# A change to a kernel

A Trainium2 kernel in Tile. Each change is traced through the code before it is run; then its result is given, and at the end why.

## The inputs

From the reference program:

~~~python
D_MODEL = 2048
BATCH = 1
SEQ = 1024
DEPTH = 1
CTX_LEN = 256
GRID_W = 64
N_DIR = 2
D_MIX = D_MODEL
SSD_WIDTH = D_MIX // 2
GDN_WIDTH = D_MIX - SSD_WIDTH
SSD_HEAD_DIM = 64
SSD_HEADS = SSD_WIDTH // SSD_HEAD_DIM
SSD_GROUPS = 2
SSD_HEADS_PER_GROUP = SSD_HEADS // SSD_GROUPS
SSD_STATE = 128
SSD_CONV_DIM = SSD_WIDTH + 2 * SSD_GROUPS * SSD_STATE
GDN_HEAD_DIM = 128
GDN_HEADS = GDN_WIDTH // GDN_HEAD_DIM
GDN_CONV_DIM = 3 * GDN_WIDTH
CONV_K = 5
CHUNK = 128
EPS = 1e-6
OFF_XBC = D_MIX
OFF_DT = OFF_XBC + SSD_CONV_DIM
OFF_QKV = OFF_DT + N_DIR * SSD_HEADS
OFF_BETA = OFF_QKV + GDN_CONV_DIM
OFF_ALPHA = OFF_BETA + N_DIR * GDN_HEADS
IN_DIM = OFF_ALPHA + N_DIR * GDN_HEADS
kernel_name = 'hybrid_ssd_gdn_prefix_dit'
_drawn_inputs = setup_inputs
def setup_inputs(seed: int = 0) -> dict:
    key = jax.random.key(seed)
    ks = jax.random.split(key, 20)
    f32 = jnp.float32
    def nrm(k, shape, s):
        return jax.random.normal(k, shape, f32) * s
    return {
        'x': nrm(ks[0], (BATCH, SEQ, D_MODEL), 1.0),
        'c': nrm(ks[1], (BATCH, D_MODEL), 1.0),
        'ctx': nrm(ks[2], (BATCH, CTX_LEN, D_MODEL), 1.0),
        'c_ctx': nrm(ks[3], (D_MODEL,), 1.0),
        'w_ada': nrm(ks[4], (DEPTH, D_MODEL, 3 * D_MODEL), 0.5 * D_MODEL ** -0.5),
        'b_ada': nrm(ks[5], (DEPTH, 3 * D_MODEL), 0.01),
        'pre_norm_w': 1.0 + nrm(ks[6], (DEPTH, D_MODEL), 0.05),
        'post_norm_w': 1.0 + nrm(ks[7], (DEPTH, D_MODEL), 0.05),
        'w_in': nrm(ks[8], (DEPTH, D_MODEL, IN_DIM), D_MODEL ** -0.5),
        'conv_ssd_w': nrm(ks[9], (DEPTH, CONV_K, SSD_CONV_DIM), CONV_K ** -0.5),
        'conv_ssd_b': nrm(ks[10], (DEPTH, SSD_CONV_DIM), 0.02),
        'conv_gdn_w': nrm(ks[11], (DEPTH, CONV_K, GDN_CONV_DIM), CONV_K ** -0.5),
        'ssd_a_log': jnp.log(jax.random.uniform(ks[12], (DEPTH, N_DIR, SSD_HEADS), f32, 1.0, 16.0)),
        'ssd_dt_bias': _dt_bias_init(ks[13], (DEPTH, N_DIR, SSD_HEADS)),
        'ssd_d': 1.0 + nrm(ks[14], (DEPTH, SSD_HEADS), 0.1),
        'ssd_norm_w': 1.0 + nrm(ks[15], (DEPTH, SSD_WIDTH), 0.05),
        'gdn_a_log': jnp.log(jax.random.uniform(ks[16], (DEPTH, N_DIR, GDN_HEADS), f32, 1.0, 16.0)),
        'gdn_dt_bias': _dt_bias_init(ks[17], (DEPTH, N_DIR, GDN_HEADS)),
        'gdn_norm_w': 1.0 + nrm(ks[18], (DEPTH, GDN_HEAD_DIM), 0.05),
        'w_out': nrm(ks[19], (DEPTH, D_MIX, D_MODEL), D_MIX ** -0.5),
    }
def setup_inputs(seed=0):
    import zlib
    import numpy as np
    out = dict(_drawn_inputs(seed))
    spreads = {}
    factors = {'ctx': 5.364,
     'c_ctx': 7.95,
     'b_ada': 4.902,
     'post_norm_w': 3.73,
     'conv_ssd_b': 7.994,
     'ssd_d': 4.766,
     'ssd_norm_w': 4.248,
     'gdn_norm_w': 7.333}
    for name, (base, spread) in spreads.items():
        noise = np.random.default_rng([zlib.crc32(name.encode()), seed]).standard_normal(out[name].shape)
        drawn = base * np.exp(spread * noise) if base else spread * noise
        out[name] = jnp.asarray(drawn.astype(out[name].dtype))
    for name, factor in factors.items():
        out[name] = (out[name] * factor).astype(out[name].dtype)
    return out
~~~

## The kernel

This version passes the check below. Parts that the changes do not touch are left out, as marked.

~~~python
from contextlib import ExitStack
import concourse.bass as bass
import concourse.tile as tile
from concourse import mybir
from concourse._compat import with_exitstack
F32 = mybir.dt.float32
F32R = mybir.dt.float32r
F16 = mybir.dt.float16
I32 = mybir.dt.int32
AF = mybir.ActivationFunctionType
ALU = mybir.AluOpType
P = 128
DM = 2048
KB = DM // P
KH = KB // 2
NL = 1024
NC = 256
T = NL + NC
NCH = T // P
NLC = NL // P
ROW = 64
EPS = 1e-6
NEG = -1.0e30
TOP = 2.0 ** 14
EXP_BITS = 0x7F800000
OFF_XBC = 2048
OFF_DT = 3584
OFF_QKV = 3616
OFF_BETA = 6688
class Layer:
    def __init__(self, ctx, tc, a, out):
        self.ctx, self.tc, self.nc, self.a, self.out = ctx, tc, tc.nc, a, out
        self.pool = lambda name, bufs=1, **kw: ctx.enter_context(tc.tile_pool(name=name, bufs=bufs, **kw))
        self.const = self.pool("const")
        self.psum = self.pool("psum", bufs=8, space=bass.MemoryType.PSUM)
        self.dram = self.pool("dram", space=bass.MemoryType.DRAM)
        self.ncopy = 0
    def ps(self, tag="m", bufs=6):
        return self.psum.tile([P, 512], F32, tag=tag, name="ps_" + tag, bufs=bufs)
    def psd(self):
        return self.ps("d", 2)
    def c(self, shape, name):
        return self.const.tile(shape, F32, tag=name, name=name)
    def transpose(self, out, in_):
        n = in_.shape[0]
        self.nc.tensor.transpose(out=out, in_=in_, identity=self.ident[:n, :n])
    def constants(self):
        nc = self.nc
        self.ident = self.c([P, P], "ident")
        self.ones = self.c([P, P], "ones")
        self.mask = self.st.tile([P, 2, P], F32, tag="mask", name="mask", bufs=1)
        self.mneg = self.c([P, 2, P], "mneg")
        nc.gpsimd.memset(self.ones, 1.0)
        nc.gpsimd.memset(self.ident, 0.0)
        nc.gpsimd.affine_select(out=self.ident, in_=self.ident, compare_op=ALU.not_equal, fill=1.0,
                                base=0, pattern=[[-1, P]], channel_multiplier=1)
        nc.gpsimd.memset(self.mneg, 0.0)
        for d, s in ((0, 1), (1, -1)):
            nc.gpsimd.affine_select(out=self.mask[:, d], in_=self.ones, compare_op=ALU.is_ge, fill=0.0,
                                    base=0, pattern=[[s, P]], channel_multiplier=-s)
            nc.gpsimd.affine_select(out=self.mneg[:, d], in_=self.mneg[:, d], compare_op=ALU.is_ge, fill=NEG,
                                    base=0, pattern=[[s, P]], channel_multiplier=-s)
        self.mhalf = self.c([P, 1], "mhalf")
        nc.gpsimd.memset(self.mhalf, -0.5)
        self.ysq = self.c([P, 9], "ysq")
        self.mone = self.c([P, 1], "mone")
        nc.gpsimd.memset(self.mone, -1.0)
        self.phalf = self.c([P, 1], "phalf")
        nc.gpsimd.memset(self.phalf, 0.5)
    def pow_(self, out, in_, e):
        n = in_.shape[-1]
        self.nc.gpsimd.tensor_tensor(out=out, in0=in_, in1=e.to_broadcast([P, n]), op=ALU.pow)
    def scale_of(self, pool, ssq, n=1):
        nc = self.nc
        pn = self.ps()
        for i in range(n):
            nc.tensor.matmul(out=pn[:, 0:1], lhsT=self.ones, rhs=ssq[:, i:i + 1], start=(i == 0), stop=(i == n - 1))
        t = pool.tile([P, 1], F32, tag="scl", name="scl", bufs=6)
        nc.vector.tensor_scalar(out=t, in0=pn[:, 0:1], scalar1=1e-30, scalar2=1e30, op0=ALU.max, op1=ALU.min)
        self.pow_(t, t, self.mhalf)
        nc.vector.tensor_scalar(out=t, in0=t, scalar1=TOP, scalar2=None, op0=ALU.mult)
        ti = t.bitcast(I32)
        nc.vector.tensor_scalar(out=ti, in0=ti, scalar1=EXP_BITS, scalar2=None, op0=ALU.bitwise_and)
        return t
    def inverse_of(self, pool, a, b):
        t = pool.tile([P, 1], F32, tag="inv", name="inv", bufs=6)
        self.nc.vector.tensor_tensor(out=t, in0=a, in1=b, op=ALU.mult)
        self.pow_(t, t, self.mone)
        return t
    def params(self):
        nc, a = self.nc, self.a
        ld = self.ctx_start.enter_context(self.tc.tile_pool(name="ld", bufs=1))
        r1 = ld.tile([112, P], F32, tag="r1", name="r1")
        r2 = ld.tile([81, P], F32, tag="r2", name="r2")
        r3 = ld.tile([120, P], F32, tag="r3", name="r3")
        rd = ld.tile([8, 2], F32, tag="rd", name="rd")
        rd2 = ld.tile([8, 2, 64], F32, tag="rd2", name="rd2")
        q = nc.sync.dma_start
        q(out=r1[0:16], in_=a["c"].rearrange("o (k p) -> (o k) p", p=P))
        q(out=r1[16:32], in_=a["c_ctx"].rearrange("(k p) -> k p", p=P))
        q(out=r1[32:80], in_=a["b_ada"].rearrange("o (k p) -> (o k) p", p=P))
        q(out=r1[80:96], in_=a["pre_norm_w"].rearrange("o (k p) -> (o k) p", p=P))
        q(out=r1[96:112], in_=a["post_norm_w"].rearrange("o (k p) -> (o k) p", p=P))
        q(out=r2[0:60], in_=a["conv_ssd_w"].rearrange("o t (k p) -> (o t k) p", p=P))
        q(out=r2[60:72], in_=a["conv_ssd_b"].rearrange("o (k p) -> (o k) p", p=P))
        q(out=r2[72:80], in_=a["ssd_norm_w"].rearrange("o (k p) -> (o k) p", p=P))
        q(out=r2[80:81], in_=a["gdn_norm_w"])
        q(out=r3, in_=a["conv_gdn_w"].rearrange("o t (k p) -> (o t k) p", p=P))
        q(out=rd, in_=a["ssd_d"].rearrange("o (b h) -> (o b) h", h=2))
        tn = ld.tile([32, P], F32, tag="tn", name="tn")
        nc.scalar.activation(out=tn, in_=r1[0:32], func=AF.Tanh, scale=0.5)
        nc.vector.scalar_tensor_tensor(out=tn, in0=tn, scalar=1.0, in1=r1[0:32], op0=ALU.add, op1=ALU.mult)
        nc.vector.tensor_scalar(out=r1[0:32], in0=tn, scalar1=0.5, scalar2=None, op0=ALU.mult)
        nc.vector.tensor_copy(out=rd2, in_=rd.unsqueeze(2).to_broadcast([8, 2, 64]))
        pt = self.ps()
        self.transpose(pt[:, 0:112], r1)
        self.transpose(pt[:, 112:193], r2)
        self.transpose(pt[:, 193:313], r3)
        self.transpose(pt[:, 313:321], rd2.rearrange("p a b -> p (a b)"))
        cols = self.c([P, 321], "cols")
        nc.vector.tensor_copy(out=cols, in_=pt[:, 0:321])
        cc = cols[:, 0:32].rearrange("p (j k) -> p k j", j=2)
        self.c4 = c4 = self.const.tile([P, KB, 4], F32R, tag="c4", name="c4")
        nc.vector.tensor_copy(out=c4[:, :, 0:2], in_=cc)
        nc.vector.tensor_tensor(out=c4[:, :, 2:4], in0=cc, in1=c4[:, :, 0:2].bitcast(F32), op=ALU.subtract)
        self.cw = ld.tile([P, KB, P], F32R, tag="cw", name="cw")
        nc.gpsimd.memset(self.cw.bitcast(F32), 0.0)
        nc.vector.tensor_copy(out=self.cw[:, :, 0:4], in_=c4.bitcast(F32))
        self.b_ada = cols[:, 32:80]
        self.pre_w = cols[:, 80:96]
        self.post_w = cols[:, 96:112]
        self.ssd_nw = cols[:, 184:192]
        self.gdn_nw = cols[:, 192:193]
        self.ssd_d = cols[:, 313:321]
        self.cw_ssd = self.c([P, 60], "cw_ssd")
        self.cb_ssd = self.c([P, 12], "cb_ssd")
        self.cw_gdn = self.c([P, 120], "cw_gdn")
        nc.vector.tensor_scalar(out=self.cw_ssd, in0=cols[:, 112:172], scalar1=0.5, scalar2=None, op0=ALU.mult)
        nc.vector.tensor_scalar(out=self.cb_ssd, in0=cols[:, 172:184], scalar1=0.5, scalar2=None, op0=ALU.mult)
        nc.vector.tensor_scalar(out=self.cw_gdn, in0=cols[:, 193:313], scalar1=0.5, scalar2=None, op0=ALU.mult)
    def start(self):
        nc, a = self.nc, self.a
        ld = self.st
        self.params()
        xs = ExitStack()
        xp = xs.enter_context(self.tc.tile_pool(name="xp", bufs=2))
        U = self.U = self.utp.tile([P, KB, T], F32, tag="u", name="u")
        U16 = U.bitcast(F16)
        self.u16 = [[U16[:, k, i * T:(i + 1) * T] for k in range(KB)] for i in range(2)]
        self.x_tiles(xp)
        self.sh = ld.tile([P, KB, 2], F32, tag="sh", name="sh", bufs=1)
        self.sc = ld.tile([P, KB, 2], F32, tag="sc", name="sc", bufs=1)
        zb = [8, 9, 10]
        wt = {m: self.w_raw(m * P, spare=(i > 0)) for i, m in enumerate(zb)}
        pz = {(m, h): self.psd() if i == 0 else self.ps() for i, m in enumerate(zb) for h in range(2)}
        for j2 in range(KB // 2):
            self.ada_block(ld, j2)
            for j in (2 * j2, 2 * j2 + 1):
                for m in zb:
                    for h in range(2):
                        nc.tensor.matmul(out=pz[m, h], lhsT=wt[m][j // KH][:, j % KH], rhs=U[:, j, h * 512:h * 512 + 512],
                                         start=(j == 0), stop=(j == KB - 1))
        for m in zb:
            for h in range(2):
                self.z_evac(m, h, pz[m, h], None)
        self.u_split(xp)
        xs.close()
    def u_split(self, ld):
        nc = self.nc
        ssq = ld.tile([P, 2], F32, tag="ssq", name="ssq", bufs=1)
        jk = ld.tile([P, KB * 2], F32, tag="jk", name="jk")
        for i, (src, f) in enumerate(((self.sc, (2.0 * DM) ** 0.5), (self.sh, 2.0 ** 0.5))):
            nc.scalar.activation(out=jk, in_=src.rearrange("p k s -> p (k s)"), func=AF.Square, scale=f * 1.01,
                                 accum_out=ssq[:, i:i + 1])
        self.us = self.c([P, 1], "us")
        nc.vector.tensor_copy(out=self.us, in_=self.scale_of(ld, ssq, 2))
        for k in range(KB):
            t = ld.tile([P, T], F32, tag="ut", name="ut", bufs=2)
            nc.vector.tensor_scalar(out=t, in0=self.U[:, k], scalar1=self.us, scalar2=None, op0=ALU.mult)
            nc.scalar.copy(out=self.u16[0][k], in_=t)
            nc.vector.tensor_tensor(out=self.u16[1][k], in0=t, in1=self.u16[0][k], op=ALU.subtract)
    def x_tiles(self, ld):
        nc, a = self.nc, self.a
        for t in range(NCH):
            src = a["x"][0, t * P:(t + 1) * P, :] if t < NLC else a["ctx"][0, (t - NLC) * P:(t - NLC + 1) * P, :]
            x = ld.tile([P, DM], F32, tag="x", name="x")
            nc.sync.dma_start(out=x, in_=src)
            ss = ld.tile([P, 4], F32, tag="ss", name="ss")
            r = ld.tile([P, 1], F32, tag="rx", name="rx")
            for g in range(4):
                jk = ld.tile([P, 512], F32, tag="jx", name="jx", bufs=1)
                nc.scalar.activation(out=jk, in_=x[:, g * 512:g * 512 + 512], func=AF.Square, accum_out=ss[:, g:g + 1])
            nc.vector.tensor_reduce(out=r, in_=ss, axis=mybir.AxisListType.X, op=ALU.add)
            nc.vector.tensor_scalar(out=r, in0=r, scalar1=1.0 / DM, scalar2=EPS, op0=ALU.mult, op1=ALU.add)
            self.pow_(r, r, self.mhalf)
            nc.vector.tensor_scalar(out=x, in0=x, scalar1=r, scalar2=None, op0=ALU.mult)
            for g in range(4):
                pt = self.ps()
                for i in range(4):
                    k = 4 * g + i
                    self.transpose(pt[:, i * P:(i + 1) * P], x[:, k * P:(k + 1) * P])
                o = self.U[:, 4 * g:4 * g + 4, t * P:(t + 1) * P]
                (nc.scalar.copy if g % 2 else nc.vector.tensor_copy)(out=o, in_=pt.rearrange("p (k t) -> p k t", t=P))
    def ada_cols(self, ld, col, n, lhsT, ps):
        nc = self.nc
        KQ = 4
        for kh in range(KB // KQ):
            w = ld.tile([P, KQ, n], F32, tag="wa", name="wa", bufs=3)
            nc.sync.dma_start(out=w, in_=self.a["w_ada"][0, kh * KQ * P:(kh + 1) * KQ * P, col:col + n]
                              .rearrange("(k p) n -> p k n", p=P))
            hi = ld.tile([P, KQ, n], F32R, tag="wah", name="wah", bufs=2)
            lo = ld.tile([P, KQ, n], F32R, tag="wal", name="wal", bufs=2)
            nc.scalar.copy(out=hi, in_=w)
            nc.vector.tensor_tensor(out=lo, in0=w, in1=hi.bitcast(F32), op=ALU.subtract)
            for k in range(KQ):
                for i, v in enumerate((hi, lo)):
                    for l in lhsT:
                        nc.tensor.matmul(out=ps[:, 0:n], lhsT=l(kh * KQ + k), rhs=v[:, k],
                                         start=(kh == 0 and k == 0 and i == 0 and l is lhsT[0]),
                                         stop=(kh == KB // KQ - 1 and k == KQ - 1 and i == 1 and l is lhsT[-1]))
    def gate_rows(self, ld):
        self.gate = self.dram.tile([4, DM], F32, tag="gate", name="gate")
        for g in range(8):
            pa = self.ps()
            self.ada_cols(ld, 2 * DM + g * 256, 256, [lambda k: self.cw[:, k]], pa)
            row = ld.tile([4, 2 * P], F32, tag="row", name="row")
            nc = self.nc
            nc.vector.tensor_copy(out=row, in_=pa[0:4, 0:2 * P])
            nc.sync.dma_start(out=self.gate[:, g * 256:(g + 1) * 256], in_=row)
    def ada_block(self, ld, j2):
        nc = self.nc
        pt = self.ps()
        for i in range(2):
            pa = self.ps()
            self.ada_cols(ld, (i * KB + 2 * j2) * P, 2 * P, [lambda k: self.cw[:, k]], pa)
            row = ld.tile([4, 2 * P], F32, tag="row", name="row")
            nc.vector.tensor_copy(out=row, in_=pa[0:4, 0:2 * P])
            for q in range(2):
                self.transpose(pt[:, (2 * q + i) * 4:(2 * q + i) * 4 + 4], row[:, q * P:(q + 1) * P])
        pc = ld.tile([P, 4, 4], F32, tag="pc", name="pc")
        nc.vector.tensor_copy(out=pc.rearrange("p a b -> p (a b)"), in_=pt[:, 0:16])
        for q in range(2):
            j = 2 * j2 + q
            sh, sc = self.sh[:, j], self.sc[:, j]
            nc.vector.scalar_tensor_tensor(out=sh, in0=pc[:, 2 * q, 0:2], scalar=self.b_ada[:, j:j + 1],
                                           in1=pc[:, 2 * q, 2:4], op0=ALU.add, op1=ALU.add)
            nc.vector.scalar_tensor_tensor(out=sc, in0=pc[:, 2 * q + 1, 0:2], scalar=self.b_ada[:, KB + j:KB + j + 1],
                                           in1=pc[:, 2 * q + 1, 2:4], op0=ALU.add, op1=ALU.add)
            nc.vector.tensor_scalar(out=sc, in0=sc, scalar1=1.0, scalar2=self.pre_w[:, j:j + 1],
                                    op0=ALU.add, op1=ALU.mult)
            for s, lo, n in ((0, 0, NL), (1, NL, NC)):
                u = self.U[:, j, lo:lo + n]
                nc.vector.tensor_scalar(out=u, in0=u, scalar1=sc[:, s:s + 1], scalar2=sh[:, s:s + 1],
                                        op0=ALU.mult, op1=ALU.add)
    def w_raw(self, col, n=P, spare=False):
        out = []
        for h in range(2):
            if spare:
                w = self.w16_tile().bitcast(F32).rearrange("p a k n -> p (a k n)").rearrange("p (k n) -> p k n", n=P)
            else:
                w = self.wp.tile([P, KH, P], F32, tag="w", name="w", bufs=3)
            w = w[:, :, 0:n]
            self.w_load(w, h, col, 0, n)
            out.append(w)
        return out
    def w_load(self, w, h, col, o, n):
        src = self.a["w_in"][0, h * KH * P:(h + 1) * KH * P, col:col + n]
        self.nc.sync.dma_start(out=w[:, :, o:o + n], in_=src.rearrange("(k p) n -> p k n", p=P))
    def w16_tile(self):
        return self.wp.tile([P, 2, KH, P], F16, tag="w16", name="w16", bufs=4)
    def split(self, w, n=P):
        nc = self.nc
        w16 = [self.w16_tile()[:, :, :, 0:n] for _ in range(2)]
        ssq = self.wp.tile([P, 2], F32, tag="wsq", name="wsq", bufs=4)
        for h in range(2):
            nc.scalar.activation(out=w16[h][:, 0], in_=w[h], func=AF.Square, accum_out=ssq[:, h:h + 1])
        t = self.scale_of(self.wp, ssq, 2)
        for h in range(2):
            nc.scalar.activation(out=w16[h][:, 0], in_=w[h], func=AF.Copy, scale=t)
            nc.vector.scalar_tensor_tensor(out=w16[h][:, 1], in0=w[h], scalar=t, in1=w16[h][:, 0],
                                           op0=ALU.mult, op1=ALU.subtract)
        return w16, self.inverse_of(self.wp, t, self.us)
    def w_pair(self, col):
        return self.split(self.w_raw(col))
    def products(self, ps, w16, k, lo, n):
        for i, (a, b) in enumerate(((0, 0), (0, 1), (1, 0))):
            self.nc.tensor.matmul(out=ps, lhsT=w16[k // KH][:, a, k % KH], rhs=self.u16[b][k][:, lo:lo + n],
                                  start=(k == 0 and i == 0), stop=(k == KB - 1 and i == 2))
    def group(self, w16, lo, n):
        ps = self.psd()[:, 0:n]
        for k in range(KB):
            self.products(ps, w16, k, lo, n)
        return ps
    def z_evac(self, m, h, ps, inv):
        nc = self.nc
        t = self.tmp.tile([P, 512], F32, tag="t", name="t")
        f = 0.5
        if inv is not None:
            f = self.wp.tile([P, 1], F32, tag="hinv", name="hinv", bufs=4)
            nc.vector.tensor_scalar(out=f, in0=inv, scalar1=0.5, scalar2=None, op0=ALU.mult)
        nc.scalar.activation(out=t, in_=ps, func=AF.Tanh, scale=f)
        nc.vector.scalar_tensor_tensor(out=t, in0=t, scalar=1.0, in1=ps, op0=ALU.add, op1=ALU.mult)
        nc.scalar.activation(out=t, in_=t, func=AF.Copy, scale=f)
        nc.sync.dma_start(out=self.zd[m][:, h * 512:h * 512 + 512], in_=t)
    def z_blocks(self, ms):
        wt = {m: self.w_pair(m * P) for m in ms}
        pz = {(m, h): self.psd() if i == 0 else self.ps() for i, m in enumerate(ms) for h in range(2)}
        for k in range(KB):
            for m in ms:
                for h in range(2):
                    self.products(pz[m, h], wt[m][0], k, h * 512, 512)
        for m in ms:
            for h in range(2):
                self.z_evac(m, h, pz[m, h], wt[m][1])
    def z_block(self, m):
        w, inv = self.w_pair(m * P)
        for h in range(2):
            self.z_evac(m, h, self.group(w, h * 512, 512), inv)
    def conv_block(self, col, taps, bias, ctx_too, pool=None):
        nc = self.nc
        w, inv = self.w_pair(col)
        tp = self.wp.tile([P, 5], F32, tag="taps", name="taps", bufs=4)
        nc.vector.tensor_scalar(out=tp, in0=taps, scalar1=inv, scalar2=None, op0=ALU.mult)
        taps = [tp[:, t:t + 1] for t in range(5)]
        d = (pool or self.cv).tile([P, T], F32, tag="cv", name="cv", bufs=1 if pool else 5)
        for lo, n, rl in ((0, 512, ROW), (512, 512, ROW)) + (((NL, NC, NC),) if ctx_too else ()):
            ps = self.group(w, lo, n)
            o = d[:, lo:lo + n]
            if bias is None:
                nc.scalar.activation(out=o, in_=ps, func=AF.Copy, scale=taps[2])
            else:
                nc.scalar.activation(out=o, in_=ps, func=AF.Identity, scale=taps[2], bias=bias)
            o3 = o.rearrange("p (r c) -> p r c", c=rl)
            p3 = ps.rearrange("p (r c) -> p r c", c=rl)
            for tap in (0, 1, 3, 4):
                s = tap - 2
                lo_o, hi_o = max(0, -s), rl - max(0, s)
                nc.vector.scalar_tensor_tensor(out=o3[:, :, lo_o:hi_o], in0=p3[:, :, lo_o + s:hi_o + s],
                                               scalar=taps[tap], in1=o3[:, :, lo_o:hi_o],
                                               op0=ALU.mult, op1=ALU.add)
            t = self.tmp.tile([P, 512], F32, tag="t", name="t")
            nc.scalar.activation(out=t[:, 0:n], in_=o, func=AF.Tanh)
            nc.vector.scalar_tensor_tensor(out=o, in0=t[:, 0:n], scalar=1.0, in1=o, op0=ALU.add, op1=ALU.mult)
        return d
    def ssd_block(self, b, ctx_too=True, pool=None):
        taps = self.cw_ssd[:, b::12]
        return self.conv_block(OFF_XBC + b * P, taps, self.cb_ssd[:, b:b + 1], ctx_too, pool)
    def gdn_block(self, b, ctx_too=True):
        taps = self.cw_gdn[:, b::24]
        return self.conv_block(OFF_QKV + b * P, taps, None, ctx_too)
    def gates(self):
        nc, a = self.nc, self.a
        st = ExitStack()
        ld = st.enter_context(self.tc.tile_pool(name="gt", bufs=1))
        t_ = lambda shape, name: ld.tile(shape, F32, tag=name, name=name)
        w = [self.wp.tile([P, KH, P], F32, tag="w", name="w", bufs=3)[:, :, 0:64] for _ in range(2)]
        for h in range(2):
            self.w_load(w[h], h, OFF_DT, 0, 32)
            self.w_load(w[h], h, OFF_BETA, 32, 32)
        w16, inv = self.split(w, 64)
        bias, neg = t_([P, 48], "bias"), t_([P, 48], "neg")
        for dst, s, g in ((bias, "ssd_dt_bias", "gdn_dt_bias"), (neg, "ssd_a_log", "gdn_a_log")):
            nc.sync.dma_start(out=dst[:, 0:32], in_=a[s].rearrange("o d h -> (o d h)").partition_broadcast(P))
            nc.sync.dma_start(out=dst[:, 32:48], in_=a[g].rearrange("o d h -> (o d h)").partition_broadcast(P))
        nc.scalar.activation(out=neg, in_=neg, func=AF.Exp)
        nc.vector.tensor_scalar(out=neg, in0=neg, scalar1=-1.0, scalar2=None, op0=ALU.mult)
        raw = t_([P, NCH, 64], "raw")
        for g, n in ((0, 8), (8, 2)):
            pt = self.ps()
            for i in range(n):
                c = g + i
                for k in range(KB):
                    for j, (x, y) in enumerate(((0, 0), (0, 1), (1, 0))):
                        nc.tensor.matmul(out=pt[:, i * 64:(i + 1) * 64], lhsT=self.u16[x][k][:, c * P:(c + 1) * P],
                                         rhs=w16[k // KH][:, y, k % KH], start=(k == 0 and j == 0), stop=(k == KB - 1 and j == 2))
            nc.vector.tensor_scalar(out=raw[:, g:g + n].rearrange("p c n -> p (c n)"), in0=pt[:, 0:n * 64],
                                    scalar1=inv, scalar2=None, op0=ALU.mult)
        self.beta = self.c([P, 16, NCH], "beta")
        be = t_([P, NCH, 16], "be")
        nc.scalar.activation(out=be, in_=raw[:, :, 32:48], func=AF.Tanh, scale=0.5)
        nc.vector.tensor_scalar(out=self.beta.rearrange("p h c -> p c h"), in0=be, scalar1=1.0, scalar2=0.5,
                                op0=ALU.add, op1=ALU.mult)
        N = NCH * 48
        x = t_([P, NCH, 48], "x")
        nc.vector.tensor_tensor(out=x[:, :, 0:32], in0=raw[:, :, 0:32],
                                in1=bias[:, 0:32].unsqueeze(1).to_broadcast([P, NCH, 32]), op=ALU.add)
        nc.vector.tensor_tensor(out=x[:, :, 32:48], in0=raw[:, :, 48:64],
                                in1=bias[:, 32:48].unsqueeze(1).to_broadcast([P, NCH, 16]), op=ALU.add)
        e, s, s2, p = (t_([P, NCH, 48], n) for n in ("e", "s", "s2", "p"))
        nc.scalar.activation(out=e, in_=x, func=AF.Abs)
        nc.scalar.activation(out=e, in_=e, func=AF.Exp, scale=-1.0)
        nc.vector.tensor_scalar(out=s, in0=e, scalar1=2.0, scalar2=None, op0=ALU.add)
        nc.vector.reciprocal(out=s, in_=s)
        nc.vector.tensor_tensor(out=s, in0=s, in1=e, op=ALU.mult)
        nc.vector.tensor_tensor(out=s2, in0=s, in1=s, op=ALU.mult)
        nc.vector.tensor_scalar(out=p, in0=s2, scalar1=2.0 / 15, scalar2=2.0 / 13, op0=ALU.mult, op1=ALU.add)
        for d in (11, 9, 7, 5, 3, 1):
            nc.vector.tensor_tensor(out=p, in0=p, in1=s2, op=ALU.mult)
            nc.vector.tensor_scalar(out=p, in0=p, scalar1=2.0 / d, scalar2=None, op0=ALU.add)
        nc.vector.tensor_tensor(out=p, in0=p, in1=s, op=ALU.mult)
        nc.vector.scalar_tensor_tensor(out=x, in0=x, scalar=0.0, in1=p, op0=ALU.max, op1=ALU.add)
        la = t_([P, NCH, 48], "la")
        nc.vector.tensor_tensor(out=la, in0=x, in1=neg.unsqueeze(1).to_broadcast([P, NCH, 48]), op=ALU.mult)
        self.gr = self.dram.tile([48, T], F32, tag="gr", name="gr")
        for d in range(2):
            rows = t_([48, T], f"rows{d}")
            for g, n in ((0, 4), (4, 4), (8, 2)):
                pt = self.ps()
                for i in range(n):
                    nc.tensor.matmul(out=pt[0:48, i * P:(i + 1) * P], lhsT=la[:, g + i], rhs=self.mask[:, d],
                                     start=True, stop=True)
                nc.scalar.copy(out=rows[:, g * P:(g + n) * P], in_=pt[0:48, 0:n * P])
            for lo in (16 * d, 32 + 8 * d):
                n = 16 if lo < 32 else 8
                nc.sync.dma_start(out=self.gr[lo:lo + n], in_=rows[lo:lo + n])
        pf, pb, pt = self.ps(), self.ps(), self.ps()
        for c in range(NCH):
            o = slice(c * 48, (c + 1) * 48)
            nc.tensor.matmul(out=pf[:, o], lhsT=self.mask[:, 0], rhs=la[:, c], start=True, stop=True)
            nc.tensor.matmul(out=pb[:, o], lhsT=self.mask[:, 1], rhs=la[:, c], start=True, stop=True)
            nc.tensor.matmul(out=pt[:, o], lhsT=self.ones, rhs=la[:, c], start=True, stop=True)
        G = self.G = self.c([P, 48, NCH], "G")
        for d, src in ((0, pf), (1, pb)):
            for lo, n in ((16 * d, 16), (32 + 8 * d, 8)):
                nc.vector.tensor_copy(out=G[:, lo:lo + n, :],
                                      in_=src[:, 0:480].rearrange("p (c j) -> p j c", j=48)[:, lo:lo + n, :])
        tot = pt[:, 0:480].rearrange("p (c j) -> p j c", j=48)
        self.eG = self.c([P, 48, NCH], "eG")
        wE = t_([P, 48, NCH], "wEt")
        self.wE = self.c([P, 16, NCH], "wE")
        self.cd = self.c([P, 48, NCH], "cd")
        self.dt = self.c([P, 32, NCH], "dt")
# ... lines 433 to 443 left out
    def gdn_prep(self, h, qT, kT, vT):
        nc, sp = self.nc, self.gp
        t_ = lambda shape, name, **kw: sp.tile(shape, F32, tag=name, name=name, **kw)
# ... lines 447 to 449 left out
        inv = t_([P, 20], "inv")
        pn = self.ps()
        for src, o, g, n in ((kT, 0, 0, 4), (kT, 0, 4, 4), (kT, 0, 8, 2), (qT, NCH, 0, 4), (qT, NCH, 4, 4)):
            sq = self.tmp.tile([P, 512], F32, tag="t", name="sq")
            nc.scalar.activation(out=sq[:, 0:n * P], in_=src[:, g * P:(g + n) * P], func=AF.Square)
            for c in range(n):
                nc.tensor.matmul(out=pn[:, o + g + c:o + g + c + 1], lhsT=sq[:, c * P:(c + 1) * P],
                                 rhs=self.ones[:, 0:1], start=True, stop=True)
        nc.vector.tensor_scalar(out=nrm[:, 0:18], in0=pn[:, 0:18], scalar1=EPS, scalar2=None, op0=ALU.add)
        self.pow_(inv[:, 0:18], nrm[:, 0:18], self.mhalf)
        kn = t_([P, NCH], "kn")
# ... lines 461 to 478 left out
        at = t_([P, 2, NLC, P], "attn")
        A = t_([P, 2, NCH, P], "A")
# ... lines 481 to 500 left out
    def invert(self, A):
        nc, sp = self.nc, self.gp
        t_ = lambda shape, name, **kw: sp.tile(shape, F32, tag=name, name=name, **kw)
        Q = 2 * NCH
        ft = t_([P, NCH, 32], "ft")
        d1 = self.dram.tile([Q, 4, 32, 32], F32, tag="d1", name="d1", bufs=2)
        d2 = self.dram.tile([Q, 4, 32, 32], F32, tag="d2", name="d2", bufs=2)
# ... lines 508 to 512 left out
        L = t_([4 * Q, 32, 32], "b4", bufs=2)
        X = t_([4 * Q, 32, 32], "b4", bufs=2)
# ... lines 515 to 545 left out
        B = lambda b: slice(32 * b, 32 * b + 32)
        pairs = [(0, 0, 1), (0, 2, 3), (1, 1, 0), (1, 3, 2)]
        D = (xt[:, f], xc[:, g])
        DT = (xc[:, f], xt[:, g])
# ... lines 550 to 564 left out
        H = lambda b: slice(64 * b, 64 * b + 64)
# ... lines 566 to 583 left out
    def gdn_chain(self, h, D):
        nc, sp = self.nc, self.gp
        t_ = lambda shape, name, **kw: sp.tile(shape, F32, tag=name, name=name, **kw)
        o = t_([P, NLC, P], "b4", bufs=2)
        S = [None, None]
# ... lines 589 to 635 left out
                    nc.tensor.matmul(out=po[:, 0:P], lhsT=D["at"][:, d, c], rhs=x, start=True, stop=True)
# ... lines 637 to 663 left out
    def ssd_quarter(self, Q, xT, BT, CT):
        nc, sp = self.nc, self.sp
        t_ = lambda shape, name, **kw: sp.tile(shape, F32, tag=name, name=name, **kw)
        R, PD = 4, 64
# ... lines 668 to 677 left out
        def xtok(c):
            px = self.ps()
            for b in range(2):
                self.transpose(px[:, b * P:(b + 1) * P], xT[b][:, c * P:(c + 1) * P])
            return h4(px[:, 0:2 * P])
# ... lines 683 to 695 left out
        def off(d, c, H):
            po = self.ps()
            nc.tensor.matmul(out=po[:, 0:R * PD], lhsT=CT[:, c * P:(c + 1) * P], rhs=H.rearrange("p r q -> p (r q)"),
                             start=True, stop=True)
            return po[:, 0:R * PD]
        H = None
        for i, c in enumerate([9, 8, 7, 6, 5, 4, 3, 2, 1, 0]):
# ... lines 703 to 705 left out
            if i < NCH - 1:
                H = state(1, c, xtok(c), H, i == 0)
        H = None
        for i, c in enumerate([8, 9, 0, 1, 2, 3, 4, 5, 6, 7]):
            px = xtok(c)
            if c < NLC:
                E = t_([P, 2, R, P], "E", bufs=2)
# ... lines 713 to 739 left out
            if i < NCH - 1:
                H = state(0, c, px, H, i == 0)
# ... lines 742 to 750 left out
    def ssd_norm(self, g):
        nc, sp = self.nc, self.sp
        t_ = lambda shape, name, **kw: sp.tile(shape, F32, tag=name, name=name, **kw)
        for hf in range(2):
            s = slice(hf * 512, hf * 512 + 512)
            y = t_([P, 4, 512], "yg")
            for b in range(4):
                z = self.tmp.tile([P, 512], F32, tag="t", name="z")
# ... lines 759 to 763 left out
            for b in range(4):
                nc.scalar.activation(out=sq[b], in_=y[:, b], func=AF.Square)
            pn = self.ps()
            for c in range(4):
                for b in range(4):
                    nc.tensor.matmul(out=pn[:, c:c + 1], lhsT=sq[b][:, c * P:(c + 1) * P], rhs=self.ones[:, 0:1],
                                     start=(b == 0), stop=(b == 3))
            rs = t_([P, 4], "rs")
            nc.vector.tensor_scalar(out=rs, in0=pn[:, 0:4], scalar1=1.0 / 512, scalar2=EPS, op0=ALU.mult, op1=ALU.add)
            self.pow_(rs, rs, self.mhalf)
            pb = self.ps()
# ... lines 775 to 782 left out
    def finish(self):
        nc, a, tc = self.nc, self.a, self.tc
        st = ExitStack()
        fp = st.enter_context(tc.tile_pool(name="fin", bufs=1))
        t_ = lambda shape, name, **kw: fp.tile(shape, F32, tag=name, name=name, **kw)
# ... lines 788 to 801 left out
        for k in order:
            y16[k] = fp.tile([P, 2, NL], F16, tag=f"y{k}", name=f"y{k}")
# ... lines 804 to 812 left out
        NG = 8
        W = DM // NG
        for g in range(NG):
            w16 = [fp.tile([P, 2, KH, W], F16, tag="wo16", name="wo16", bufs=3) for _ in range(2)]
# ... lines 817 to 851 left out
    def build(self):
        tc = self.tc
        self.zd = [self.dram.tile([P, NL], F32, tag=f"zd{m}", name=f"zd{m}") for m in range(16)]
        self.yd = [self.dram.tile([P, NL], F32, tag=f"yd{m}", name=f"yd{m}") for m in range(16)]
        self.yr = [self.dram.tile([P, NL], F32, tag=f"yr{m}", name=f"yr{m}") for m in range(8)]
        main = ExitStack()
        pool = lambda name, bufs: main.enter_context(tc.tile_pool(name=name, bufs=bufs))
        self.utp = pool("ut", 1)
        self.wp = pool("wp", 2)
        self.tmp = pool("tmp", 2)
        self.ctx_start = ExitStack()
        self.st = self.ctx_start.enter_context(tc.tile_pool(name="st", bufs=2))
# ... lines 864 to 872 left out
        with tc.tile_pool(name="gp", bufs=1) as self.gp:
# ... lines 874 to 878 left out
        with tc.tile_pool(name="sp", bufs=1) as self.sp:
            for g in range(2):
                BT = self.ssd_block(8 + g)
                CT = self.ssd_block(10 + g, ctx_too=False, pool=self.sp)
# ... lines 883 to 892 left out
def hybrid_layer_kernel(ctx, tc, a, out):
    Layer(ctx, tc, a, out).build()
_INS = ['x', 'c', 'ctx', 'c_ctx', 'w_ada', 'b_ada', 'pre_norm_w', 'post_norm_w', 'w_in', 'conv_ssd_w', 'conv_ssd_b',
        'conv_gdn_w', 'ssd_a_log', 'ssd_dt_bias', 'ssd_d', 'ssd_norm_w', 'gdn_a_log', 'gdn_dt_bias', 'gdn_norm_w',
        'w_out']
def kernel(**inputs):
# ... lines 899 to 904 left out
    for name in _INS:
        v = _np.ascontiguousarray(inputs[name])
        arrays[f"in_{name}_dram"] = v
        args[name] = nc.dram_tensor(f"in_{name}_dram", v.shape, mybir.dt.from_np(v.dtype), kind="ExternalInput").ap()
    out = nc.dram_tensor("out_0_dram", (1, NL, DM), F32, kind="ExternalOutput").ap()
# ... lines 910 to 914 left out
~~~

## The check

Each version is built for the chip and then run in the instruction-level simulator with its race detector on. The run must end, and the outputs must be finite and agree with the reference within bounds. A version can fail by a data race, a semaphore race, a deadlock, NaN or inf, wrong values, a read of memory that it has not written, or a refusal by the build. The simulator fills memory that was never written with NaN and refuses most reads of bytes that still belong to an earlier tile. Tile gives a tile its slot at its first write; tiles of one tag take their slots in the order in which the code first writes them, while other ready work may be reordered; a deadlock over slots is found when the kernel is built. The race detector takes semaphore waits and drains, with what follows from them, as order. Queue order serves between TensorE's matmuls and transposes, except in the row-tile case below; on another engine it does not order a compute instruction's write after an earlier compute instruction's read, whatever the distance. It also counts as data races, when nothing orders them, two engines on one PSUM bank and 32-partition quadrant, reads included; two matmuls from different row tiles of one tiling mode into one bank and quadrant; and two Pool instructions in which different Q7 cores both read or both write the same 16 partitions, the cores being counted from each operand's start partition. A wait on an engine's compute instruction covers its earlier compute instructions. Most reads of SBUF or PSUM bytes last written under another tensor's name are refused, padding included.

## Change 1, to the kernel above

~~~diff
--- before.py
+++ after.py
@@ -35,7 +35,7 @@
         self.psum = self.pool("psum", bufs=8, space=bass.MemoryType.PSUM)
         self.dram = self.pool("dram", space=bass.MemoryType.DRAM)
         self.ncopy = 0
-    def ps(self, tag="m", bufs=6):
+    def ps(self, tag="m", bufs=5):
         return self.psum.tile([P, 512], F32, tag=tag, name="ps_" + tag, bufs=bufs)
     def psd(self):
         return self.ps("d", 2)
@@ -72,7 +72,7 @@
         self.nc.gpsimd.tensor_tensor(out=out, in0=in_, in1=e.to_broadcast([P, n]), op=ALU.pow)
     def scale_of(self, pool, ssq, n=1):
         nc = self.nc
-        pn = self.ps()
+        pn = self.ps("s", 1)
         for i in range(n):
             nc.tensor.matmul(out=pn[:, 0:1], lhsT=self.ones, rhs=ssq[:, i:i + 1], start=(i == 0), stop=(i == n - 1))
         t = pool.tile([P, 1], F32, tag="scl", name="scl", bufs=6)
~~~

### Trace

1. Hunk 1: the default of `ps` goes from `bufs=6` to `bufs=5`. This touches PSUM tag "m", which every `self.ps()` caller uses. Hunk 2: in `scale_of`, `pn = self.ps()` becomes `pn = self.ps("s", 1)`, a new tag "s" with one slot of [P, 512] F32. Tag "d" keeps 2 slots.

2. Space. A [P, 512] F32 tile is 2048 bytes per partition, one bank. The new sum is m 5 + d 2 + s 1 = 8 banks, and the Trainium skill's PSUM page gives 8 banks per partition. The old sum was 6 + 2 = 8. The sum fits exactly and nothing overlaps.

3. Does the single "s" slot hold up? In `scale_of`, `pn[:, 0:1]` is written by the two matmuls (start at i=0, stop at i=1) and read by one `nc.vector.tensor_scalar(out=t, in0=pn[:, 0:1], ...)`. After that read the tile is dead. Nothing between the write and the read asks for a second "s" tile. `z_blocks` calls `w_pair` three times in sequence when given three blocks, and each call's `pn` frees after its own clamp. Column 0 is written before it is read, and the operands are the same as before. The "s" tag closes on that one reader.

4. Who holds "m" slots longest among the printed lines? In `start`, `pz = {(m, h): self.psd() if i == 0 else self.ps() ...}` runs over three m and two h, which is 2 "d" tiles and 4 "m" tiles. Each accumulates with `start=(j == 0), stop=(j == KB - 1)` and is read only in `z_evac` after the j2 loop. From the first matmul at j=0 until j=15 is done, four "m" slots are occupied.

5. `ada_block` runs inside the same loop. It makes `pt = self.ps()` and, per i, `pa = self.ps()`. The first writes in code order are pa(i=0) by the `ada_cols` matmuls, pt by `self.transpose(pt[:, ...], row...)`, then pa(i=1).

6. Trip j2=0: the pz tiles have no slot yet, since their first write follows `self.ada_block(ld, j2)`. pa0, pt and pa1 take up to 3 of 5 slots and are released after the `row` copies and the `pc` copy. Then the matmuls at j=0 give the four pz "m" tiles their slots. Four are held and one is free.

7. Trip j2=1: pa0 takes the fifth slot. `nc.vector.tensor_copy(out=row, in_=pa[0:4, 0:2 * P])` reads it and it is released. pt's first write, the transpose of that row, takes the freed slot. Now 4 pz + pt = 5 of 5.

8. Can pa1 get a slot? pt's last accessor is `nc.vector.tensor_copy(out=pc..., in_=pt[:, 0:16])`, which comes after the i=1 transposes into pt. Those transposes read `row` of i=1, copied from pa1. So pt cannot be released before pa1 is written, and pa1 cannot be written before a slot frees.

9. Could a pz tile free instead? Each needs its matmuls up to j=15 with `rhs=U[:, j, ...]`. U[:, 2] is rewritten in `ada_block(ld, 1)` from `sc` and `sh`, which come from `pc`, hence from pt and pa1. The pz tiles therefore wait on the same chain. The cycle has no exit.

10. Could reordering avoid it? First writes within a tag keep code order, so pa1 cannot go before pt, and the pz tiles, first written in trip 0, cannot move behind the pa and pt of trip 1. The "d" and "s" slots are other tags and cannot lend a bank. With six "m" slots the peak was 4 + pt + pa1 = 6, exactly enough.

11. Remaining places. `z_blocks` with three blocks holds 4 "m" tiles, with its `scale_of` calls made before and on tag "s", so it fits 5. `gates` holds pf, pb and pt, 3 tiles. `x_tiles` uses one per group. Parts of `gates`, `gdn_chain`, `invert`, `ssd_quarter` and `finish` are left out; the verdict does not need them.

12. Weighing. The new tag is sound, and the bank total is legal. The shortage of "m" slots in `start` at j2=1 is certain on every schedule and is met while slots are being assigned, before any simulation. The forecast is a slot deadlock found at build time.

Verdict before the run: it deadlocks (chance of passing: 3 in 100).

### Result

The version deadlocked.

~~~text
DeadlockException: Deadlock detected!
Tile w16_1896 (needed by I-1899, InstActivation from kernel.py::276) is waiting for a slot of tag 'w16' (without tag= or offset=, a tile's tag is its name) of pool 'wp' (bufs=4); all of that tag's slots are held by w16_593, w16_595, w16_597, w16_599.
Tile w_1894 (needed by I-1895, InstDMACopy from kernel.py::268) is waiting for a slot of tag 'w' (without tag= or offset=, a tile's tag is its name) of pool 'wp' (bufs=3); all of that tag's slots are held by w_1892, w_589, w_591.
Tile ps_m_816 (needed by I-823, InstMatmult from kernel.py::218) is waiting for a slot of tag 'm' of pool 'psum' (bufs=5); all of that tag's slots are held by ps_m_603, ps_m_604, ps_m_605, ps_m_606, ps_m_754.
Tile wah_847 (needed by I-849, InstTensorCopy from kernel.py::213) is waiting for a slot of tag 'wah' (without tag= or offset=, a tile's tag is its name) of pool 'st' (bufs=2); all of that tag's slots are held by wah_819, wah_833.
Tile wa_917 (needed by I-918, InstDMACopy from kernel.py::209) is waiting for a slot of tag 'wa' (without tag= or offset=, a tile's tag is its name) of pool 'st' (bufs=3); all of that tag's slots are held by wa_845, wa_859, wa_903.
If the tiles on a line above must be live at the same time, raise bufs= for their tag or give some of them another tag.
  line 910, in kernel: with _tile.TileContext(nc) as tc:
~~~

## Trying a fix

Steps 7 to 9 found it: ps_m_603 to ps_m_606 are the four accumulators, ps_m_754 is pt, and ps_m_816 is pa1, wanted by I-823. The other lines queue behind. A repair must take pt off tag "m"; slot "s" is idle throughout that loop.

~~~diff
--- before.py
+++ after.py
@@ -230,5 +230,5 @@
     def ada_block(self, ld, j2):
         nc = self.nc
-        pt = self.ps()
+        pt = self.ps("s", 1)
         for i in range(2):
             pa = self.ps()
~~~

With pt on "s", the loop holds four accumulators in "m" and leaves the fifth slot to pa0, then pa1, each released by its row copy. Every pt ends at its pc copy, before the next block and before scale_of in u_split, so one "s" slot serves. The total stays 5 + 2 + 1 = 8 banks. The remaining risk is a left-out part that needs six "m" tiles at once; the printed parts need fewer. Chance of passing: 82 in 100.

The patched version passed the check.

The run confirms that the build now assigns every slot and that the outputs pass; the patched version was not run on a chip. The patch cures the fault and keeps both hunks of the change. It gives up a bank used by `scale_of` alone: `pt` now shares "s", and from the second trip on each `pt` waits there for the previous copy into `pc`. The words "must take pt off tag "m"" above are too strict: with both `pa` tiles of `ada_block` on "s" instead, the loop would hold four `pz` tiles and `pt`, five "m" tiles; that repair was not run. No other printed place needs mending.

## Why change 1 failed

The deciding rule comes from the check's description: a tile gets its slot at its first write, and tiles of one tag are first written in code order. A tile already holding a slot keeps it until its last use, even when that use waits for a later tile of the same tag. Before the change, the sixth "m" slot let the second `pa` be written while `pt` and the four `pz` tiles were live.

On a chip. The build stops while the instructions are being ordered, so no program exists and nothing reaches a chip.

The trace in hindsight. Steps 8 and 9 decided it and hold: step 8 ties the release of `pt` to the second `pa`, and step 9 closes the other exit through the `pz` tiles.

The result settles that the build stops on tag "m", and that tag "s" is not among the tags waited for. Step 11's fit of `z_blocks` assumes three blocks per call, while the calls lie in left-out lines of `build`; the patched version, also with 5 "m" slots, shows no deadlock there or in the other left-out parts.

To carry over. When a tag of an SBUF or PSUM pool loses a slot, recount the peak of tiles live together among all that still use the tag, above all where accumulators stay open across a loop whose body holds one tile while it first writes another.
